# A change to a kernel

A Trainium2 kernel in Tile for eight cores. Each change is traced through the code before it is run; then its result is given, and at the end why.

## The inputs

From the reference program:

~~~python
D_MODEL = 1024
BATCH = 1
SEQ = 1024
DEPTH = 1
D_MIX = D_MODEL
DIL_HEAD_DIM = 64
DIL_HEADS = (D_MIX // 2) // DIL_HEAD_DIM
DIL_WIDTH = DIL_HEADS * DIL_HEAD_DIM
DIL_BRANCHES = ((128, 1), (512, 4), (2048, 16))
MLA_NOPE = 128
MLA_ROPE = 64
MLA_QK_DIM = MLA_NOPE + MLA_ROPE
MLA_V_DIM = 128
MLA_HEADS = (D_MIX - DIL_WIDTH) // MLA_V_DIM
MLA_WIDTH = MLA_HEADS * MLA_V_DIM
MLA_Q_RANK = 256
MLA_KV_RANK = 128
ROPE_BASE = 10000.0
REL_BUCKETS = 32
REL_MAX_DIST = 2048
D_FF = 2816
FFN_RESID = 0.5
Q_BLOCK = 128
EPS = 1e-6
IN_COLS = 3 * DIL_WIDTH + MLA_Q_RANK + MLA_KV_RANK + MLA_ROPE
kernel_name = "hymba_dilated_mla_macaron"
_drawn_inputs = setup_float32
def setup_float32(seed: int = 0) -> dict:
    key = jax.random.key(0)
    ks = jax.random.split(key, 24)
    f32 = jnp.float32
    def w(k, shape, fan_in):
        return jax.random.normal(k, (DEPTH,) + shape, f32) * fan_in ** -0.5
    def g(k, dim):
        return 1.0 + 0.02 * jax.random.normal(k, (DEPTH, dim), f32)
    return {
        "x": jax.random.normal(ks[0], (BATCH, SEQ, D_MODEL), f32),
        "ffn1_norm": g(ks[1], D_MODEL),
        "ffn1_w_gate": w(ks[2], (D_MODEL, D_FF), D_MODEL),
        "ffn1_w_up": w(ks[3], (D_MODEL, D_FF), D_MODEL),
        "ffn1_w_down": w(ks[4], (D_FF, D_MODEL), D_FF),
        "mix_norm": g(ks[5], D_MODEL),
        "w_in": w(ks[6], (D_MODEL, IN_COLS), D_MODEL),
        "dil_q_norm": g(ks[7], DIL_HEAD_DIM),
        "dil_k_norm": g(ks[8], DIL_HEAD_DIM),
        "rel_bias": 0.2 * jax.random.normal(ks[9], (DIL_HEADS, REL_BUCKETS), f32),
        "mla_q_a_norm": g(ks[10], MLA_Q_RANK),
        "mla_w_q_b": w(ks[11], (MLA_Q_RANK, MLA_HEADS * MLA_QK_DIM), MLA_Q_RANK),
        "mla_kv_a_norm": g(ks[12], MLA_KV_RANK),
        "mla_w_kv_b": w(ks[13], (MLA_KV_RANK, MLA_HEADS * (MLA_NOPE + MLA_V_DIM)), MLA_KV_RANK),
        "mla_q_norm": g(ks[14], MLA_QK_DIM),
        "mla_k_norm": g(ks[15], MLA_QK_DIM),
        "out_norm_dil": g(ks[16], DIL_WIDTH),
        "out_norm_mla": g(ks[17], MLA_WIDTH),
        "w_out": w(ks[18], (D_MIX, D_MODEL), D_MIX),
        "ffn2_norm": g(ks[19], D_MODEL),
        "ffn2_w_gate": w(ks[20], (D_MODEL, D_FF), D_MODEL),
        "ffn2_w_up": w(ks[21], (D_MODEL, D_FF), D_MODEL),
        "ffn2_w_down": w(ks[22], (D_FF, D_MODEL), D_FF),
    }
def setup_float32(seed=0):
    import zlib
    import numpy as np
    out = dict(_drawn_inputs(seed))
    spreads = {}
    factors = {'ffn1_norm': 4.865,
     'dil_q_norm': 5.832,
     'dil_k_norm': 6.389,
     'mla_q_a_norm': 5.551,
     'mla_kv_a_norm': 3.82,
     'mla_q_norm': 6.075,
     'mla_k_norm': 6.414,
     'out_norm_dil': 107.705,
     'out_norm_mla': 113.059,
     'ffn2_norm': 27.362,
     'rel_bias': 3.199}
    for name, (base, spread) in spreads.items():
        noise = np.random.default_rng([zlib.crc32(name.encode()), seed]).standard_normal(out[name].shape)
        drawn = base * np.exp(spread * noise) if base else spread * noise
        out[name] = __import__('jax').numpy.asarray(drawn.astype(out[name].dtype))
    for name, factor in factors.items():
        out[name] = (out[name] * factor).astype(out[name].dtype)
    return out
def setup_inputs():
    return {k: jnp.asarray(v).astype(jnp.bfloat16) for k, v in setup_float32(0).items()}
~~~

## The kernel

This version passes the check below. Parts that the changes do not touch are left out, as marked.

~~~python
import math
import ml_dtypes
import numpy as np
from concourse import bass, mybir
BF = mybir.dt.bfloat16
F16 = mybir.dt.float16
F32 = mybir.dt.float32
AF = mybir.ActivationFunctionType
ALU = mybir.AluOpType
AX = mybir.AxisListType
EPS = 1e-6
NEG = -30000.0
G = [list(range(8))]
def input_shard_spec():
    return {
        "x": (None, "core_a", None),
        "ffn1_w_gate": (None, None, ("core_b", "hbm")),
        "ffn1_w_up": (None, None, ("core_b", "hbm")),
        "ffn1_w_down": (None, ("core_b", "hbm"), None),
        "rel_bias": (("core_a", "core_b", "hbm"), None),
    }
def _bucket(dist):
    max_exact = 16
    d = np.maximum(dist, 1).astype(np.float32)
    large = max_exact + (np.log(d / max_exact) / np.log(2048 / max_exact) * 16).astype(np.int32)
    large = np.minimum(large, 31)
    return np.where(dist < max_exact, dist, large).astype(np.int32)
def _tables():
    i = np.arange(1152)
    d = 1023 - i
    dc = np.maximum(d, 0)
    mult = (dc <= 128).astype(int) + ((dc % 4 == 0) & (dc <= 512)) + (dc % 16 == 0)
# ... lines 33 to 42 left out
        pos = 128 * b2 + 16 * s + 8 * j + u8
# ... lines 44 to 47 left out
        pos = (128 * (p // 16) + 16 * c + p % 16).astype(np.float32)
# ... lines 49 to 54 left out
    jsel = np.zeros((64, 2, 128), np.float32)
# ... lines 56 to 59 left out
def kernel(tc, ins, outs):
    nc = tc.nc
    out = outs[0]
    PE, V, S, P, SY = nc.tensor, nc.vector, nc.scalar, nc.gpsimd, nc.sync
# ... lines 64 to 72 left out
    def after(ins, on, sync=False):
        tc.add_manual_dep(ins.ins, on.ins.name, mybir.DependencyInfo(mybir.DependencyClass.Sync if sync else mybir.DependencyClass.NoSync, mybir.DependencyReason.DATA))
        return ins
    last_tab = [None]
    def tab(ins):
        if last_tab[0] is not None:
            after(ins, last_tab[0])
        last_tab[0] = ins
        return ins
    from contextlib import ExitStack
    with ExitStack() as st:
        cst = st.enter_context(tc.sbuf_pool(name="cst", bufs=1))
        wk = st.enter_context(tc.sbuf_pool(name="wk", bufs=2))
        big = st.enter_context(tc.sbuf_pool(name="big", bufs=1))
        dram = st.enter_context(tc.tile_pool(name="dram", bufs=1, space=bass.MemoryType.DRAM))
        def bt(shape, off, name, dt=BF):
            return big.tile(shape, dt, name=name, offset=off)
        HF = F16
# ... lines 91 to 103 left out
        w_out = bt([128, 8, 1024], 0, "w_out")
# ... lines 105 to 108 left out
        identb = cst.tile([128, 128], BF, name="identb")
        SY.dma_start(out=xh[:, 0, :], in_=xr[:, 0])
        SY.dma_start(out=identb[:], in_=c_id[:, :])
        for b in range(1, 4):
            SY.dma_start(out=xh[:, b, :], in_=xr[:, b])
        nrm1 = cst.tile([8, 128], BF, name="nrm1")
        S.dma_start(out=nrm1[:], in_=ins["ffn1_norm"][0:1, :].rearrange("o (k p) -> (o k) p", p=128))
        tab(S.preload_act_table_set("natural_log_exp_and_others"))
        epsT = cst.tile([128, 1], F32, name="epsT")
        V.memset(epsT[:], EPS)
        nrm = cst.tile([32, 128], BF, name="nrm")
# ... lines 120 to 122 left out
        for lo, hi in ((0, 256), (256, 512), (512, 640)):
            SY.dma_start(out=wg[:, :, lo:hi], in_=wgd[:, :, lo:hi])
            SY.dma_start(out=wu[:, :, lo:hi], in_=wud[:, :, lo:hi])
        SY.dma_start(out=wl[:, :, 0:64], in_=wgd[:, :, 640:704])
        SY.dma_start(out=wl[:, :, 64:128], in_=wud[:, :, 640:704])
        def rows(name, r0, k, w=128, lo=0):
            SY.dma_start(out=nrm[r0:r0 + k, 0:w], in_=ins[name][0:1, lo:lo + k * w].rearrange("o (k p) -> (o k) p", p=w))
        rows("mix_norm", 0, 8)
# ... lines 131 to 139 left out
        rb = cst.tile([34, 1], BF, name="rb")
        P.memset(rb[:], 1.0)
        SY.dma_start(out=rb[0:32, :], in_=ins["rel_bias"][:, :].rearrange("o n -> n o"))
        oh = bt([34, 1152], 0, "oh", F16)
        SY.dma_start(out=oh[:], in_=c_oh[:, :])
        wdd = ins["ffn1_w_down"][0]
        SY.dma_start(out=wd[:, 0:5, :], in_=wdd[0:640, :].rearrange("(k p) f -> p k f", p=128))
        SY.dma_start(out=wd[64:128, 5, :], in_=wdd[640:704, :])
        P.memset(wd[0:64, 5, :], 0.0)
        P.memset(h1[0:64, 5, :], 0.0)
        esel = cst.tile([128, 4, 128], HF, name="esel")
        SY.dma_start(out=esel[:], in_=c_esel[:, :, :])
        jsel = cst.tile([64, 2, 128], F32, name="jsel")
        SY.dma_start(out=jsel[:], in_=c_jsel[:, :, :])
        nhalf = cst.tile([128, 1], F32, name="nhalf")
        P.memset(nhalf[:], -0.5)
        maskt = cst.tile([128, 256], HF, name="maskt")
        SY.dma_start(out=maskt[:], in_=c_mask[bass.ds(pid & 1, 1), :, :].rearrange("o p f -> (o p) f"))
        rope = cst.tile([128, 64], F32, name="rope")
        SY.dma_start(out=rope[:], in_=c_rope[bass.ds(pid, 1), :, :].rearrange("o p f -> (o p) f"))
        rg = cst.tile([128, 2, 64], BF, name="rg")
        SY.dma_start(out=rg[:, 0, :], in_=ins["mla_q_norm"][0:1, 128:192].partition_broadcast(128))
        SY.dma_start(out=rg[:, 1, :], in_=ins["mla_k_norm"][0:1, 128:192].partition_broadcast(128))
        wid = ins["w_in"][0].rearrange("(k p) f -> p k f", p=128)
        for lo, hi in ((1536, 1984), (0, 512), (512, 1024), (1024, 1536)):
            SY.dma_start(out=w_in[:, :, lo:hi], in_=wid[:, :, lo:hi])
        SY.dma_start(out=w_qb[:], in_=ins["mla_w_q_b"][0].rearrange("(k p) f -> p k f", p=128))
        SY.dma_start(out=w_kvb[:], in_=ins["mla_w_kv_b"][0])
# ... lines 168 to 170 left out
        CH = [(0, 512), (512, 512), (1024, 512), (1536, 512), (2048, 512), (2560, 256)]
        offs = [53248, 69632, 86016, 102400, 118784, 135168]
        g2, u2w = {}, {}
        last_pre, gate_on = [None], [None]
        def pre(ins):
            if last_pre[0] is not None:
                after(ins, last_pre[0])
            if gate_on[0] is not None:
                after(ins, gate_on[0], True)
            last_pre[0] = ins
        def load_g(i):
            lo, n = CH[i]
            g2[i] = bt([128, 8, n], offs[i], f"g2_{i}")
            pre(SY.dma_start(out=g2[i][:], in_=g2d[:, :, lo:lo + n]))
        def load_u(i):
            lo, n = CH[i]
            u2w[i] = bt([128, 8, n], offs[i] + 16 * n, f"u2_{i}")
            pre(SY.dma_start(out=u2w[i][:], in_=u2d[:, :, lo:lo + n]))
        wd2k = {}
        def load_d(i, off, n=4):
            a = bt([128, n, 1024], off, f"wd2_{i}")
            pre(SY.dma_start(out=a[:], in_=d2d[:, 4 * i:4 * i + n, :]))
            for k in range(n):
                wd2k[4 * i + k] = a[:, k, :]
        load_g(0)
        def rsq(dst, src, dim, bias):
            tab(S.activation(out=dst, in_=src, func=AF.Ln, scale=1.0 / dim, bias=bias))
            tab(S.activation(out=dst, in_=dst, func=AF.Exp, scale=-0.5))
        ident = cst.tile([128, 128], F16, name="ident")
        gT1 = cst.tile([128, 8], F32, name="gT1")
        gT = cst.tile([128, 32], F32, name="gT")
        ps = tc.psum_pool(name="ps1", bufs=1, reuse_waits="tile")
        with ps as pp:
            V.tensor_copy(ident[:], identb[:])
            gps = pp.tile([128, 8], BF, name="gps", tag="tp", bufs=2)
            PE.transpose(gps[:], nrm1[:], identb[0:8, 0:8])
            V.tensor_copy(gT1[:], gps[:])
            rx = cst.tile([128, 4], F32, name="rx")
            sx = cst.tile([128, 4], F32, name="sx")
            xn, tps = [], []
            def nrm_x(b):
                if b % 2 == 0:
                    junk = wk.tile([128, 1024], BF, name="junk", bufs=1)
                    S.activation(out=junk[:], in_=xh[:, b, :], func=AF.Square, accum_out=sx[:, b:b + 1])
                else:
                    junk2 = wk.tile([128, 1024], BF, name="junk2", bufs=1)
# ... lines 217 to 220 left out
                tp = pp.tile([128, 8, 128], HF, name="tp", tag="tp", bufs=2)
                for k in range(8):
                    PE.transpose(tp[:, k, :], t[:, 128 * k:128 * (k + 1)], ident[:])
                tps.append(tp)
            def ev_x(b):
                tp, bs = tps[b], slice(128 * b, 128 * (b + 1))
                nv = 5
                V.tensor_tensor(out=xT[:, 0:nv, bs], in0=tp[:, 0:nv], in1=gT1[:, 0:nv].unsqueeze(2).to_broadcast([128, nv, 128]), op=ALU.mult)
                for k in range(nv, 8):
                    S.activation(out=xT[:, k, bs], in_=tp[:, k], func=AF.Copy, scale=gT1[:, k:k + 1])
            nrm_x(0); nrm_x(1); ev_x(0); ev_x(1)
            pgu = [[pp.tile([128, 512], F32, name="pg", tag="A", bufs=4) for _ in range(2)] for _ in range(2)]
            def gu_half(m, h):
                for w, t in ((wg, pgu[m][0]), (wu, pgu[m][1])):
                    for k in range(8):
                        PE.matmul(t[:, 256 * h:256 * (h + 1)], w[:, k, 128 * m:128 * (m + 1)], xT[:, k, 256 * h:256 * (h + 1)], start=k == 0, stop=k == 7)
# ... lines 237 to 242 left out
            def prep_a():
                gps = pp.tile([128, 32], BF, name="gps", tag="tp", bufs=2)
                PE.transpose(gps[:], nrm[:], identb[0:32, 0:32])
                V.tensor_copy(gT[:], gps[:])
                gd = cst.tile([64, 1], F32, name="gd")
                V.scalar_tensor_tensor(out=gd[:], in0=gT[0:64, 27:28], scalar=-0.125, in1=gT[0:64, 28:29], op0=ALU.mult, op1=ALU.mult)
                gn = cst.tile([128, 1], F32, name="gn")
                V.scalar_tensor_tensor(out=gn[:], in0=gT[:, 29:30], scalar=192 ** -0.5, in1=gT[:, 30:31], op0=ALU.mult, op1=ALU.mult)
                return gd, gn
            tb = cst.tile([128, 1024], F16, name="tb")
            def prep_tb():
                rbb = wk.tile([34, 128], BF, name="rbb", bufs=1)
                V.tensor_copy(rbb[:], rb[:].to_broadcast([34, 128]))
                gdr = dram.tile([128, 1152], F16, name="gdr")
                grow = bt([128, 1152], 4096, "grow", F16)
                for c in range(3):
                    cs = slice(384 * c, 384 * (c + 1))
                    pb = pp.tile([128, 384], F32, name="pb", tag="B", bufs=2)
# ... lines 261 to 265 left out
            rt = cst.tile([128, 2, 2, 64], F32, name="rt")
            def prep_rope():
                cosb, sinb = rope[:, 0:32], rope[:, 32:64]
                for i, sc in ((0, 192 ** -0.5), (1, 1.0)):
                    V.scalar_tensor_tensor(out=rt[:, i, 0, 0:32], in0=rg[:, i, 0:32], scalar=sc, in1=cosb, op0=ALU.mult, op1=ALU.mult)
                    V.scalar_tensor_tensor(out=rt[:, i, 0, 32:64], in0=rg[:, i, 32:64], scalar=sc, in1=cosb, op0=ALU.mult, op1=ALU.mult)
                    V.scalar_tensor_tensor(out=rt[:, i, 1, 0:32], in0=rg[:, i, 32:64], scalar=-sc, in1=sinb, op0=ALU.mult, op1=ALU.mult)
                    V.scalar_tensor_tensor(out=rt[:, i, 1, 32:64], in0=rg[:, i, 0:32], scalar=sc, in1=sinb, op0=ALU.mult, op1=ALU.mult)
            for m in range(5):
                if m < 2:
                    pg, pu = pgu[m]
                else:
                    pg = pp.tile([128, 512], F32, name="pg", tag="A", bufs=4)
                    pu = pp.tile([128, 512], F32, name="pu", tag="A", bufs=4)
# ... lines 280 to 282 left out
                sg = wk.tile([128, 512], HF, name="sg")
# ... lines 284 to 290 left out
            pg = pp.tile([128, 512], F32, name="pg", tag="A", bufs=4)
            for k in range(8):
                PE.matmul(pg[:], wl[:, k, :], xT[:, k, :], start=k == 0, stop=k == 7)
            sg = wk.tile([128, 512], HF, name="sg")
# ... lines 295 to 298 left out
            CP = [(0, 512), (512, 256), (768, 256)]
            x1 = cst.tile([128, 1024], F32, name="x1")
            with tc.collective(replica_groups=G, shared_outs=[r_[:] for r_ in rcv], sems=3) as cc:
                for c, (lo, w) in enumerate(CP):
                    cs = slice(lo, lo + w)
                    for b in range(4):
                        pd = pp.tile([128, 512], F32, name="pd", tag="B", bufs=2)
# ... lines 306 to 308 left out
                    inc = cc.remote_dma_broadcast_einops(rcv[c][:], snd[c][:], remote_sem=cc.sems[c], rearrange="R (S u) b f -> S (R u) b f", sizes={"u": 16})
                    cc.wait_inc(cc.sems[c], inc, acquire=[rcv[c][:]])
            hT = cst.tile([128, 8, 128], HF, name="hT", tag="hT")
            ss1 = cst.tile([128, 2], F32, name="ss1")
            px = [None, None]
            hp = None
            for c, (lo, w) in enumerate(CP):
                if c < 2:
                    hp = pp.tile([128, 4, 128], F32, name="hp", tag="A", bufs=4)
                    px[c] = pp.tile([128, 512], F32, name="px", tag="B", bufs=2)
# ... lines 319 to 327 left out
                if c != 1:
                    i = min(c, 1)
                    junk = wk.tile([128, 1024], BF, name="junk", bufs=1)
# ... lines 331 to 334 left out
            E = cst.tile([128, 3], F32, name="E")
            eE = cst.tile([128, 3], F32, name="eE")
# ... lines 337 to 339 left out
            def proj(lo, n):
                t = pp.tile([128, 512], F32, name="pj", tag="A", bufs=4)
                for k in range(8):
                    PE.matmul(t[:, 0:n], hT[:, k, :], w_in[:, k, lo:lo + n], start=k == 0, stop=k == 7)
                return t
# ... lines 345 to 359 left out
            OT = bt([128, 8, 128], o, "OT", HF); o += 2048
            with tc.collective(replica_groups=G, shared_outs=[rD[:], vD[:], rB[:], q1[:], k1[:], vM[:]], sems=6) as cc:
                pm = proj(1536, 448)
                cn = wk.tile([128, 384], HF, name="cn", bufs=1)
                V.tensor_copy(cn[:], pm[:, 0:384])
                sl = wk.tile([128, 3], F32, name="sl")
                for i, (lo, hi) in enumerate(((0, 256), (256, 384), (384, 448))):
                    junk = wk.tile([128, 1024], BF, name="junk", bufs=1)
                    S.activation(out=junk[:, 0:hi - lo], in_=pm[:, lo:hi], func=AF.Square, accum_out=sl[:, i:i + 1])
                pe_k = wk.tile([128, 64], F32, name="pe_k", bufs=1)
                S.copy(pe_k[:], pm[:, 384:448])
                def dil_sq(t):
                    sq = wk.tile([128, 512], F32, name="dsq", bufs=1)
                    S.activation(out=sq[:], in_=t[:], func=AF.Square)
                    s8 = wk.tile([128, 8], F32, name="s8")
                    V.tensor_reduce(out=s8[:], in_=sq[:].rearrange("p (h c) -> p h c", h=8), axis=AX.X, op=ALU.add)
                    rsq(s8[:], s8[:], 64, eE[:, 0:1])
                    return s8
                def dil_norm(t, s8):
                    qn = wk.tile([128, 512], HF, name="qn", tag="qn")
                    V.tensor_tensor(out=qn[:].rearrange("p (h c) -> p h c", h=8), in0=t[:].rearrange("p (h c) -> p h c", h=8), in1=s8[:].unsqueeze(2).to_broadcast([128, 8, 64]), op=ALU.mult)
                    return qn
                def dil_tr(qn):
                    tq = pp.tile([64, 8, 128], HF, name="tp", tag="tp", bufs=2)
                    for hh in range(8):
                        PE.transpose(tq[:, hh, :], qn[:, 64 * hh:64 * (hh + 1)], ident[:])
                    return tq
                tpq = proj(0, 512)
                tp = pp.tile([128, 3, 128], HF, name="tp", tag="tp", bufs=2)
                for k in range(3):
                    PE.transpose(tp[:, k, :], cn[:, 128 * k:128 * (k + 1)], ident[:])
                cT = wk.tile([128, 3, 128], HF, name="cT", bufs=1)
# ... lines 392 to 396 left out
                R2 = cst.tile([128, 2], F32, name="R2")
                tab(S.activation(out=R2[:], in_=E[:, 0:2], func=AF.Ln))
                tab(S.activation(out=R2[:], in_=R2[:], func=AF.Exp, scale=-0.5))
                pq = [pp.tile([128, 384], F32, name="pq", tag="B", bufs=2) for _ in range(2)]
                pk = [pp.tile([128, 512], F32, name="pkv", tag="A", bufs=4) for _ in range(2)]
# ... lines 402 to 407 left out
                rho = cst.tile([128, 3], F32, name="rho")
# ... lines 409 to 413 left out
                u1 = wk.tile([128, 64], F32, name="u1", bufs=1)
                u2 = wk.tile([128, 64], F32, name="u2", bufs=1)
# ... lines 416 to 419 left out
                s4 = wk.tile([128, 4], F32, name="s4")
                for hh in range(4):
                    junk = wk.tile([128, 1024], BF, name="junk", bufs=1)
                    S.activation(out=junk[:, 0:192], in_=pq[hh // 2][:, 192 * (hh % 2):192 * (hh % 2) + 192], func=AF.Square, accum_out=s4[:, hh:hh + 1])
                rsq(s4[:], s4[:], 192, eE[:, 2:3])
                qf = wk.tile([128, 4, 192], HF, name="qf", bufs=1)
                t1 = wk.tile([128, 4, 64], F32, name="t1", bufs=1)
                t2 = wk.tile([128, 4, 64], F32, name="t2", bufs=1)
# ... lines 428 to 439 left out
                s4k = wk.tile([128, 4], F32, name="s4k")
                for hh in range(4):
                    junk = wk.tile([128, 1024], BF, name="junk", bufs=1)
# ... lines 443 to 453 left out
                inc = cc.remote_dma_broadcast_einops(rD[:], sD[:], remote_sem=cc.sems[0], rearrange="R p S f -> S p R f")
                cc.wait_inc(cc.sems[0], inc, acquire=[rD[:]])
                S.activation(out=sV[:].rearrange("p s f -> p (s f)"), in_=tv[:], func=AF.Copy, scale=R2[:, 0:1])
                inc = cc.remote_dma_broadcast_einops(vD[:], sV[:], remote_sem=cc.sems[1], rearrange="R (b u) S f -> S (R u) b f", sizes={"u": 16})
                cc.wait_inc(cc.sems[1], inc, acquire=[vD[:]])
                tq1 = pp.tile([128, 4, 128], HF, name="tp", tag="tp", bufs=2)
                for hh in range(4):
                    PE.transpose(tq1[:, hh, :], qf[:, hh, 0:128], ident[:])
                kf = wk.tile([128, 4, 192], HF, name="kf", bufs=1)
                rkp = wk.tile([128, 4], F32, name="rkp", bufs=1)
# ... lines 464 to 469 left out
                tq2 = pp.tile([64, 4, 128], HF, name="tp", tag="tp", bufs=2)
# ... lines 471 to 476 left out
                tk2 = pp.tile([64, 4, 128], HF, name="tp", tag="tp", bufs=2)
# ... lines 478 to 480 left out
                tk1 = pp.tile([128, 4, 128], HF, name="tp", tag="tp", bufs=2)
                for hh in range(4):
                    PE.transpose(tk1[:, hh, :], kf[:, hh, 0:128], ident[:])
                V.tensor_copy(sA[:, :, 64:192].rearrange("p (h j) f -> p h j f", j=2), tk1[:].unsqueeze(2).to_broadcast([128, 4, 2, 128]))
                for c in range(2):
                    kv = pk[c][:].rearrange("p (h c) -> p h c", h=2)
                    S.activation(out=sA[:, 4 * c:4 * c + 4, 192:320].rearrange("p (h j) f -> p h j f", j=2), in_=kv[:, :, 128:256].unsqueeze(2).to_broadcast([128, 2, 2, 128]), func=AF.Copy, scale=R2[:, 1:2])
                inc = cc.remote_dma_broadcast_einops(rB[:], sB[:], remote_sem=cc.sems[2], rearrange="R p S f -> S p R f")
                cc.wait_inc(cc.sems[2], inc, acquire=[rB[:]])
                inc = cc.remote_dma_broadcast_einops(q1[:], sA[:, :, 0:64], remote_sem=cc.sems[3], rearrange="R p S f -> S p R f")
                cc.wait_inc(cc.sems[3], inc, acquire=[q1[:]])
                inc = cc.remote_dma_broadcast_einops(k1[:], sA[:, :, 64:192], remote_sem=cc.sems[4], rearrange="R p S f -> S p R f")
                cc.wait_inc(cc.sems[4], inc, acquire=[k1[:]])
                inc = cc.remote_dma_broadcast_einops(vM[:], sA[:, :, 192:320], remote_sem=cc.sems[5], rearrange="R (b u) S f -> S (R u) b f", sizes={"u": 16})
                cc.wait_inc(cc.sems[5], inc, acquire=[vM[:]])
        with tc.psum_pool(name="ps2", bufs=1, reuse_waits="tile") as pp, \
             tc.collective(replica_groups=G, shared_outs=[Od[:], Om[:]], sems=2) as cc:
            cnt = [0]
            last_o = [None]
            def softmax_pv(Sp, n, vt, vw, dest, nm, sc):
                i = cnt[0] % 3
                cnt[0] += 1
                l = wk.tile([128, 1], F32, name="l")
                pb = bt([128, 1024], 40960 + 2048 * i, f"Pb{cnt[0]}", HF)
                tab(S.activation(out=pb[:, 0:n], in_=Sp[:, 0:n], func=AF.Exp, bias=nm[:], scale=sc, accum_out=l[:]))
                rl = wk.tile([128, 1], F32, name="rl")
                V.reciprocal(rl[:], l[:])
                kb = n // 128
                tp = pp.tile([128, 8, 128], HF, name="tp", tag="tp", bufs=2)
                for k in range(kb):
                    PE.transpose(tp[:, k, :], pb[:, 128 * k:128 * (k + 1)], ident[:])
                pt = bt([128, 8, 128], 47104 + 2048 * i, f"PT{cnt[0]}", HF)
                V.tensor_copy(pt[:, 0:kb, :], tp[:, 0:kb, :])
                po = pp.tile([128, 128], F32, name="po", tag="po", bufs=2)
                for k in range(kb):
                    PE.matmul(po[:, 0:vw], pt[:, k, :], vt[:, k, :], start=k == 0, stop=k == kb - 1)
                last_o[0] = S.activation(out=dest, in_=po[:, 0:vw], func=AF.Copy, scale=rl[:])
            dq = rD[:].rearrange("c s (w b u) -> c w b s u", w=2, b=8)
            qD = bt([64, 8, 128], 145408, "qD", HF)
            for i in (6, 4, 2, 0):
                P.tensor_copy(qD[:, i:i + 2, :].rearrange("c b (s u) -> c b s u", u=16), dq[:, 0, i:i + 2])
            k1v = k1[:].rearrange("c s (b u) -> c b s u", u=16)
            k2v = rB[:, :, 64:192].rearrange("c s (b u) -> c b s u", u=16)
            q1c = bt([128, 4, 128], 137216, "q1c", HF)
            q2c = bt([64, 4, 128], 138240, "q2c", HF)
            P.tensor_copy(q1c[:].rearrange("c q (s w) -> c q s w", w=16), q1[:].rearrange("c s (q w) -> c q s w", w=16))
            P.tensor_copy(q2c[:].rearrange("c q (s w) -> c q s w", w=16), rB[:, :, 0:64].rearrange("c s (q w) -> c q s w", w=16))
            def dil_block(i):
                n = 128 * (i + 1)
                Sp = pp.tile([128, 1024], F32, name="Sp", tag="S", bufs=2)
                for lo in range(0, n, 512):
                    w = min(512, n - lo)
                    kbs = slice(lo // 128, (lo + w) // 128)
                    PE.matmul(Sp[:, lo:lo + w], qD[:, i, :], dq[:, 1, kbs], start=True, stop=True)
                nm = wk.tile([128, 1], F32, name="nm")
                x0 = 896 - 128 * i
                V.tensor_tensor_reduce(out=Sp[:, 0:n], in0=Sp[:, 0:n], in1=tb[:, x0:x0 + n], scale=1.0, scalar=3.0e38, op0=ALU.add, op1=ALU.min, accum_out=nm[:])
                softmax_pv(Sp, n, vD, 64, oD[:, i, :], nm, -1.0)
            def mla_block(qq):
                n = 256 * (qq + 1)
                Sp = pp.tile([128, 1024], F32, name="Sp", tag="S", bufs=2)
                for lo in range(0, n, 512):
                    w = min(512, n - lo)
                    kbs = slice(lo // 128, (lo + w) // 128)
                    last = lo + w == n
                    PE.matmul(Sp[:, lo:lo + w], q1c[:, qq, :], k1v[:, kbs], start=True, stop=False)
                    PE.matmul(Sp[:, lo:lo + w], q2c[:, qq, :], k2v[:, kbs], start=False, stop=not last)
                    if last:
                        PE.matmul(Sp[:, n - 256:n], ident[:], maskt[:], start=False, stop=True)
                nm = wk.tile([128, 1], F32, name="nm")
                V.tensor_reduce(out=nm[:], in_=Sp[:, 0:n], axis=AX.X, op=ALU.max, negate=True)
                softmax_pv(Sp, n, vM, 128, oM[:, qq, :], nm, 1.0)
            dil_block(7); dil_block(6); dil_block(5)
            gate_on[0] = last_o[0]
            wod = ins["w_out"][0].rearrange("(k p) f -> p k f", p=128)
            pre(SY.dma_start(out=w_out[:, 0:4], in_=wod[:, 0:4]))
            pre(SY.dma_start(out=w_out[:, 4:8], in_=wod[:, 4:8]))
            load_u(2)
            mla_block(3); dil_block(4); dil_block(3); mla_block(2)
            dil_block(2); dil_block(1); dil_block(0)
            inc = cc.remote_dma_broadcast_einops(Od[:], oD[:], remote_sem=cc.sems[0], rearrange="R (S u) b f -> S (b u) R f", sizes={"u": 16})
            cc.wait_inc(cc.sems[0], inc, acquire=[Od[:]])
            mla_block(1)
            gate_on[0] = last_o[0]
            load_g(3)
            mla_block(0)
            inc = cc.remote_dma_broadcast_einops(Om[:], oM[:], remote_sem=cc.sems[1], rearrange="R (S w) q f -> S (q w) R f", sizes={"w": 16})
            cc.wait_inc(cc.sems[1], inc, acquire=[Om[:]])
        with tc.psum_pool(name="ps3", bufs=1, reuse_waits="tile") as pp:
            omv = Om[:].rearrange("p (h j) f -> p j h f", j=2)
            tp = pp.tile([128, 4, 128], HF, name="tp", tag="tp", bufs=2)
            for k in range(4):
                PE.transpose(tp[:, k, :], Od[:, 2 * k:2 * k + 2, :].rearrange("p r f -> p (r f)"), ident[:])
            V.tensor_tensor(out=OT[:, 0:4, :], in0=tp[:], in1=gT[:, 16:20].unsqueeze(2).to_broadcast([128, 4, 128]), op=ALU.mult)
            junk = wk.tile([128, 1024], BF, name="junk", bufs=1)
            rd = wk.tile([128, 1], F32, name="ssd")
            S.activation(out=junk[:, 0:512], in_=Od[:].rearrange("p r f -> p (r f)"), func=AF.Square, accum_out=rd[:])
            rsq(rd[:], rd[:], 512, epsT[:])
            yd = []
            for c in range(2):
                cs = slice(512 * c, 512 * (c + 1))
                py = pp.tile([128, 512], F32, name="py", tag="A", bufs=4)
                for k in range(4):
                    PE.matmul(py[:], OT[:, k, :], w_out[:, k, cs], start=k == 0, stop=k == 3)
                V.scalar_tensor_tensor(out=x1[:, cs], in0=py[:], scalar=rd[:], in1=x1[:, cs], op0=ALU.mult, op1=ALU.add)
            tp = pp.tile([128, 4, 2, 64], HF, name="tp", tag="tp", bufs=2)
            for hh in range(4):
                for j in range(2):
                    PE.transpose(tp[:, hh, j, :], omv[:, j, hh], ident[0:64, 0:64])
            for hh in range(4):
                V.tensor_scalar(out=OT[:, 4 + hh, :].rearrange("p (b j u) -> p j b u", b=8, j=2), in0=tp[:, hh].rearrange("p j (b u) -> p j b u", u=8), scalar1=gT[:, 20 + hh:21 + hh], scalar2=None, op0=ALU.mult)
            ssm = wk.tile([64, 2], F32, name="ssm")
            for j in range(2):
                junk = wk.tile([128, 1024], BF, name="junk", bufs=1)
                gate_on[0] = S.activation(out=junk[0:64, 0:512].rearrange("p (h f) -> p h f", h=4), in_=omv[:, j], func=AF.Square, accum_out=ssm[:, j:j + 1])
            load_u(3); load_g(4); load_u(4); load_g(5); load_u(5)
            load_d(0, 16384); load_d(1, 24576); load_d(2, 32768); load_d(3, 143360); load_d(4, 151552); load_d(5, 159744, 2)
            prm = pp.tile([128, 1], F32, name="prm", tag="tp", bufs=2)
            for j in range(2):
                PE.matmul(prm[:], jsel[:, j, :], ssm[:, j:j + 1], start=j == 0, stop=j == 1)
            rm = wk.tile([128, 1], F32, name="rm")
            rsq(rm[:], prm[:], 512, epsT[:])
            tab(S.preload_act_table_set("silu_and_others"))
            x2b = cst.tile([128, 1024], HF, name="x2b", tag="x1b")
            ss2 = cst.tile([128, 2], F32, name="ss2")
            hT2 = cst.tile([128, 8, 128], HF, name="hT2", tag="hT")
            for c in range(2):
                cs = slice(512 * c, 512 * (c + 1))
                py = pp.tile([128, 512], F32, name="py", tag="A", bufs=4)
                for k in range(4, 8):
                    PE.matmul(py[:], OT[:, k, :], w_out[:, k, cs], start=k == 4, stop=k == 7)
                V.scalar_tensor_tensor(out=x2b[:, cs], in0=py[:], scalar=rm[:], in1=x1[:, cs], op0=ALU.mult, op1=ALU.add)
                junk = wk.tile([128, 1024], BF, name="junk", bufs=1)
                S.activation(out=junk[:, 0:512], in_=x2b[:, cs], func=AF.Square, accum_out=ss2[:, c:c + 1])
                tp = pp.tile([128, 4, 128], HF, name="tp", tag="tp", bufs=2)
                for k in range(4):
                    PE.transpose(tp[:, k, :], x2b[:, 512 * c + 128 * k:512 * c + 128 * (k + 1)], ident[:])
                V.tensor_tensor(out=hT2[:, 4 * c:4 * c + 4, :], in0=tp[:], in1=gT[:, 8 + 4 * c:12 + 4 * c].unsqueeze(2).to_broadcast([128, 4, 128]), op=ALU.mult)
            r2 = wk.tile([128, 1], F32, name="ss2s")
            V.tensor_tensor(out=r2[:], in0=ss2[:, 0:1], in1=ss2[:, 1:2], op=ALU.add)
            P.tensor_scalar(out=r2[:], in0=r2[:], scalar1=1.0 / 1024, scalar2=EPS, op0=ALU.mult, op1=ALU.add)
            P.tensor_tensor(out=r2[:], in0=r2[:], in1=nhalf[:], op=ALU.pow)
            h2T = bt([128, 22, 128], 163840, "h2T")
            for i, (lo, n) in enumerate(CH):
                pg = pp.tile([128, 512], F32, name="pg", tag="A", bufs=4)
                pu = pp.tile([128, 512], F32, name="pu", tag="A", bufs=4)
                for w, t in ((g2[i], pg), (u2w[i], pu)):
                    for k in range(8):
                        PE.matmul(t[:, 0:n], hT2[:, k, :], w[:, k, :], start=k == 0, stop=k == 7)
                sg = wk.tile([128, 512], HF, name="sg")
                tab(S.activation(out=sg[:, 0:n], in_=pg[:, 0:n], func=AF.Silu, scale=r2[:]))
                h2 = wk.tile([128, 512], BF, name="h2", tag="qn")
                V.scalar_tensor_tensor(out=h2[:, 0:n], in0=pu[:, 0:n], scalar=r2[:], in1=sg[:, 0:n], op0=ALU.mult, op1=ALU.mult)
                tp = pp.tile([128, 4, 128], BF, name="tp", tag="tp", bufs=2)
                nb = n // 128
                for k in range(nb):
                    PE.transpose(tp[:, k, :], h2[:, 128 * k:128 * (k + 1)], identb[:])
                V.tensor_copy(h2T[:, lo // 128:lo // 128 + nb, :], tp[:, 0:nb, :])
            ov = out[0].rearrange("(b p) f -> p b f", b=8)
            FP = [(0, 384), (384, 256), (640, 256), (896, 128)]
            fin, fo = [], 0
            for c, (lo, w) in enumerate(FP):
                fin.append(bt([128, 8, w], fo, f"fin{c}")); fo += 16 * w
            with tc.collective(replica_groups=G, shared_outs=[f_[:] for f_ in fin], sems=4) as cc:
                for c, (lo, w) in enumerate(FP):
                    cs = slice(lo, lo + w)
                    py = pp.tile([128, 512], F32, name="py", tag="B", bufs=2)
                    for k in range(22):
                        PE.matmul(py[:, 0:w], h2T[:, k, :], wd2k[k][:, cs], start=k == 0, stop=k == 21)
                    yo = cst.tile([128, w], BF, name=f"yo{c}")
                    V.scalar_tensor_tensor(out=yo[:], in0=py[:, 0:w], scalar=0.5, in1=x2b[:, cs], op0=ALU.mult, op1=ALU.add)
                    inc = cc.remote_dma_broadcast_einops(fin[c][:], yo[:], remote_sem=cc.sems[c], repeat="R (b u) f -> S (R u) b f", sizes={"u": 16})
                    cc.wait_inc(cc.sems[c], inc, acquire=[fin[c][:]])
                    SY.dma_start(out=ov[:, :, cs], in_=fin[c][:])
~~~

## The check

Each version is built for the chip and then run in the instruction-level simulator with its race detector on. The run must end, and the outputs must be finite and agree with the reference within bounds. A version can fail by a data race, a semaphore race, a deadlock, NaN or inf, wrong values, a read of memory that it has not written, or a refusal by the build. The simulator fills memory that was never written with NaN and refuses most reads of bytes that still belong to an earlier tile. Tile gives a tile its slot at its first write; tiles of one tag take their slots in the order in which the code first writes them, while other ready work may be reordered; a deadlock over slots is found when the kernel is built. The race detector takes semaphore waits and drains, with what follows from them, as order. Queue order serves between TensorE's matmuls and transposes, except in the row-tile case below; on another engine it does not order a compute instruction's write after an earlier compute instruction's read, whatever the distance. It also counts as data races, when nothing orders them, two engines on one PSUM bank and 32-partition quadrant, reads included; two matmuls from different row tiles of one tiling mode into one bank and quadrant; and two Pool instructions in which different Q7 cores both read or both write the same 16 partitions, the cores being counted from each operand's start partition. A wait on an engine's compute instruction covers its earlier compute instructions. Most reads of SBUF or PSUM bytes last written under another tensor's name are refused, padding included.

## Change 1, to the kernel above

~~~diff
--- before.py
+++ after.py
@@ -79,6 +79,18 @@
             after(ins, last_tab[0])
         last_tab[0] = ins
         return ins
+    class Seq:
+        def __init__(self, eng):
+            self.eng, self.last = eng, None
+        def __getattr__(self, name):
+            f = getattr(self.eng, name)
+            def g(*a, **k):
+                ins = f(*a, **k)
+                if self.last is not None:
+                    after(ins, self.last)
+                self.last = ins
+                return ins
+            return g
     from contextlib import ExitStack
     with ExitStack() as st:
         cst = st.enter_context(tc.sbuf_pool(name="cst", bufs=1))
@@ -193,9 +205,9 @@
             for k in range(n):
                 wd2k[4 * i + k] = a[:, k, :]
         load_g(0)
-        def rsq(dst, src, dim, bias):
-            tab(S.activation(out=dst, in_=src, func=AF.Ln, scale=1.0 / dim, bias=bias))
-            tab(S.activation(out=dst, in_=dst, func=AF.Exp, scale=-0.5))
+        def rsq(dst, src, dim, bias, eng=S):
+            tab(eng.activation(out=dst, in_=src, func=AF.Ln, scale=1.0 / dim, bias=bias))
+            tab(eng.activation(out=dst, in_=dst, func=AF.Exp, scale=-0.5))
         ident = cst.tile([128, 128], F16, name="ident")
         gT1 = cst.tile([128, 8], F32, name="gT1")
         gT = cst.tile([128, 32], F32, name="gT")
@@ -495,26 +507,8 @@
                 cc.wait_inc(cc.sems[5], inc, acquire=[vM[:]])
         with tc.psum_pool(name="ps2", bufs=1, reuse_waits="tile") as pp, \
              tc.collective(replica_groups=G, shared_outs=[Od[:], Om[:]], sems=2) as cc:
-            cnt = [0]
             last_o = [None]
-            def softmax_pv(Sp, n, vt, vw, dest, nm, sc):
-                i = cnt[0] % 3
-                cnt[0] += 1
-                l = wk.tile([128, 1], F32, name="l")
-                pb = bt([128, 1024], 40960 + 2048 * i, f"Pb{cnt[0]}", HF)
-                tab(S.activation(out=pb[:, 0:n], in_=Sp[:, 0:n], func=AF.Exp, bias=nm[:], scale=sc, accum_out=l[:]))
-                rl = wk.tile([128, 1], F32, name="rl")
-                V.reciprocal(rl[:], l[:])
-                kb = n // 128
-                tp = pp.tile([128, 8, 128], HF, name="tp", tag="tp", bufs=2)
-                for k in range(kb):
-                    PE.transpose(tp[:, k, :], pb[:, 128 * k:128 * (k + 1)], ident[:])
-                pt = bt([128, 8, 128], 47104 + 2048 * i, f"PT{cnt[0]}", HF)
-                V.tensor_copy(pt[:, 0:kb, :], tp[:, 0:kb, :])
-                po = pp.tile([128, 128], F32, name="po", tag="po", bufs=2)
-                for k in range(kb):
-                    PE.matmul(po[:, 0:vw], pt[:, k, :], vt[:, k, :], start=k == 0, stop=k == kb - 1)
-                last_o[0] = S.activation(out=dest, in_=po[:, 0:vw], func=AF.Copy, scale=rl[:])
+            PEq, Vq, Sq = Seq(PE), Seq(V), Seq(S)
             dq = rD[:].rearrange("c s (w b u) -> c w b s u", w=2, b=8)
             qD = bt([64, 8, 128], 145408, "qD", HF)
             for i in (6, 4, 2, 0):
@@ -525,97 +519,144 @@
             q2c = bt([64, 4, 128], 138240, "q2c", HF)
             P.tensor_copy(q1c[:].rearrange("c q (s w) -> c q s w", w=16), q1[:].rearrange("c s (q w) -> c q s w", w=16))
             P.tensor_copy(q2c[:].rearrange("c q (s w) -> c q s w", w=16), rB[:, :, 0:64].rearrange("c s (q w) -> c q s w", w=16))
-            def dil_block(i):
-                n = 128 * (i + 1)
-                Sp = pp.tile([128, 1024], F32, name="Sp", tag="S", bufs=2)
+            order = [(0, 7), (0, 6), (0, 5), (1, 3), (0, 4), (0, 3), (1, 2), (0, 2), (0, 1), (0, 0), (1, 1), (1, 0)]
+            NB = len(order)
+            Sps, nms, pbs, ls, tps, pts, pos = ({} for _ in range(7))
+            blk = lambda x: (256 if order[x][0] else 128) * (order[x][1] + 1)
+            def st_qk(x):
+                mla, i = order[x]
+                n = blk(x)
+                Sps[x] = Sp = pp.tile([128, 1024], F32, name="Sp", tag="S", bufs=3)
                 for lo in range(0, n, 512):
                     w = min(512, n - lo)
                     kbs = slice(lo // 128, (lo + w) // 128)
-                    PE.matmul(Sp[:, lo:lo + w], qD[:, i, :], dq[:, 1, kbs], start=True, stop=True)
-                nm = wk.tile([128, 1], F32, name="nm")
-                x0 = 896 - 128 * i
-                V.tensor_tensor_reduce(out=Sp[:, 0:n], in0=Sp[:, 0:n], in1=tb[:, x0:x0 + n], scale=1.0, scalar=3.0e38, op0=ALU.add, op1=ALU.min, accum_out=nm[:])
-                softmax_pv(Sp, n, vD, 64, oD[:, i, :], nm, -1.0)
-            def mla_block(qq):
-                n = 256 * (qq + 1)
-                Sp = pp.tile([128, 1024], F32, name="Sp", tag="S", bufs=2)
-                for lo in range(0, n, 512):
-                    w = min(512, n - lo)
-                    kbs = slice(lo // 128, (lo + w) // 128)
+                    if not mla:
+                        PEq.matmul(Sp[:, lo:lo + w], qD[:, i, :], dq[:, 1, kbs], start=True, stop=True)
+                        continue
                     last = lo + w == n
-                    PE.matmul(Sp[:, lo:lo + w], q1c[:, qq, :], k1v[:, kbs], start=True, stop=False)
-                    PE.matmul(Sp[:, lo:lo + w], q2c[:, qq, :], k2v[:, kbs], start=False, stop=not last)
+                    PEq.matmul(Sp[:, lo:lo + w], q1c[:, i, :], k1v[:, kbs], start=True, stop=False)
+                    PEq.matmul(Sp[:, lo:lo + w], q2c[:, i, :], k2v[:, kbs], start=False, stop=not last)
                     if last:
-                        PE.matmul(Sp[:, n - 256:n], ident[:], maskt[:], start=False, stop=True)
-                nm = wk.tile([128, 1], F32, name="nm")
-                V.tensor_reduce(out=nm[:], in_=Sp[:, 0:n], axis=AX.X, op=ALU.max, negate=True)
-                softmax_pv(Sp, n, vM, 128, oM[:, qq, :], nm, 1.0)
-            dil_block(7); dil_block(6); dil_block(5)
-            gate_on[0] = last_o[0]
-            wod = ins["w_out"][0].rearrange("(k p) f -> p k f", p=128)
-            pre(SY.dma_start(out=w_out[:, 0:4], in_=wod[:, 0:4]))
-            pre(SY.dma_start(out=w_out[:, 4:8], in_=wod[:, 4:8]))
-            load_u(2)
-            mla_block(3); dil_block(4); dil_block(3); mla_block(2)
-            dil_block(2); dil_block(1); dil_block(0)
-            inc = cc.remote_dma_broadcast_einops(Od[:], oD[:], remote_sem=cc.sems[0], rearrange="R (S u) b f -> S (b u) R f", sizes={"u": 16})
-            cc.wait_inc(cc.sems[0], inc, acquire=[Od[:]])
-            mla_block(1)
-            gate_on[0] = last_o[0]
-            load_g(3)
-            mla_block(0)
+                        PEq.matmul(Sp[:, n - 256:n], ident[:], maskt[:], start=False, stop=True)
+            def st_max(x):
+                mla, i = order[x]
+                n, Sp = blk(x), Sps[x]
+                nms[x] = nm = wk.tile([128, 1], F32, name="nm", bufs=6)
+                if mla:
+                    Vq.tensor_reduce(out=nm[:], in_=Sp[:, 0:n], axis=AX.X, op=ALU.max, negate=True)
+                else:
+                    x0 = 896 - 128 * i
+                    Vq.tensor_tensor_reduce(out=Sp[:, 0:n], in0=Sp[:, 0:n], in1=tb[:, x0:x0 + n], scale=1.0, scalar=3.0e38, op0=ALU.add, op1=ALU.min, accum_out=nm[:])
+            def st_exp(x):
+                n = blk(x)
+                ls[x] = wk.tile([128, 1], F32, name="l", bufs=6)
+                pbs[x] = bt([128, 1024], 40960 + 2048 * (x % 3), f"Pb{x}", HF)
+                tab(Sq.activation(out=pbs[x][:, 0:n], in_=Sps[x][:, 0:n], func=AF.Exp, bias=nms[x][:], scale=1.0 if order[x][0] else -1.0, accum_out=ls[x][:]))
+            def st_tr(x):
+                tps[x] = pp.tile([128, 8, 128], HF, name="tp", tag="tp", bufs=1)
+                for k in range(blk(x) // 128):
+                    PEq.transpose(tps[x][:, k, :], pbs[x][:, 128 * k:128 * (k + 1)], ident[:])
+            def st_ev(x):
+                kb = blk(x) // 128
+                pts[x] = bt([128, 8, 128], 47104 + 2048 * (x % 3), f"PT{x}", HF)
+                Vq.tensor_copy(pts[x][:, 0:kb, :], tps[x][:, 0:kb, :])
+                Vq.reciprocal(ls[x][:], ls[x][:])
+            def st_pv(x):
+                vt, vw = (vM, 128) if order[x][0] else (vD, 64)
+                kb = blk(x) // 128
+                pos[x] = pp.tile([128, 128], F32, name="po", tag="po", bufs=1)
+                for k in range(kb):
+                    PEq.matmul(pos[x][:, 0:vw], pts[x][:, k, :], vt[:, k, :], start=k == 0, stop=k == kb - 1)
+            def st_out(x):
+                mla, i = order[x]
+                dest, vw = (oM[:, i, :], 128) if mla else (oD[:, i, :], 64)
+                last_o[0] = Sq.activation(out=dest, in_=pos[x][:, 0:vw], func=AF.Copy, scale=ls[x][:])
+            for x in range(3):
+                st_qk(x)
+                st_max(x)
+                st_exp(x)
+            for x in range(NB):
+                st_tr(x)
+                if x + 3 < NB:
+                    st_qk(x + 3)
+                st_ev(x)
+                if x + 3 < NB:
+                    st_max(x + 3)
+                if x > 0:
+                    st_pv(x - 1)
+                if x + 3 < NB:
+                    st_exp(x + 3)
+                if x > 0:
+                    st_out(x - 1)
+                if x == 3:
+                    gate_on[0] = last_o[0]
+                    wod = ins["w_out"][0].rearrange("(k p) f -> p k f", p=128)
+                    pre(SY.dma_start(out=w_out[:, 0:4], in_=wod[:, 0:4]))
+                    pre(SY.dma_start(out=w_out[:, 4:8], in_=wod[:, 4:8]))
+                    load_u(2)
+                if x == 10:
+                    inc = cc.remote_dma_broadcast_einops(Od[:], oD[:], remote_sem=cc.sems[0], rearrange="R (S u) b f -> S (b u) R f", sizes={"u": 16})
+                    cc.wait_inc(cc.sems[0], inc, acquire=[Od[:]])
+            st_pv(NB - 1)
+            st_out(NB - 1)
             inc = cc.remote_dma_broadcast_einops(Om[:], oM[:], remote_sem=cc.sems[1], rearrange="R (S w) q f -> S (q w) R f", sizes={"w": 16})
             cc.wait_inc(cc.sems[1], inc, acquire=[Om[:]])
         with tc.psum_pool(name="ps3", bufs=1, reuse_waits="tile") as pp:
+            PEq, Vq, Sq = Seq(PE), Seq(V), Seq(S)
             omv = Om[:].rearrange("p (h j) f -> p j h f", j=2)
             tp = pp.tile([128, 4, 128], HF, name="tp", tag="tp", bufs=2)
             for k in range(4):
-                PE.transpose(tp[:, k, :], Od[:, 2 * k:2 * k + 2, :].rearrange("p r f -> p (r f)"), ident[:])
-            V.tensor_tensor(out=OT[:, 0:4, :], in0=tp[:], in1=gT[:, 16:20].unsqueeze(2).to_broadcast([128, 4, 128]), op=ALU.mult)
+                PEq.transpose(tp[:, k, :], Od[:, 2 * k:2 * k + 2, :].rearrange("p r f -> p (r f)"), ident[:])
+            Vq.tensor_tensor(out=OT[:, 0:4, :], in0=tp[:], in1=gT[:, 16:20].unsqueeze(2).to_broadcast([128, 4, 128]), op=ALU.mult)
             junk = wk.tile([128, 1024], BF, name="junk", bufs=1)
             rd = wk.tile([128, 1], F32, name="ssd")
-            S.activation(out=junk[:, 0:512], in_=Od[:].rearrange("p r f -> p (r f)"), func=AF.Square, accum_out=rd[:])
-            rsq(rd[:], rd[:], 512, epsT[:])
-            yd = []
+            Sq.activation(out=junk[:, 0:512], in_=Od[:].rearrange("p r f -> p (r f)"), func=AF.Square, accum_out=rd[:])
+            rsq(rd[:], rd[:], 512, epsT[:], Sq)
+            pyd = []
             for c in range(2):
                 cs = slice(512 * c, 512 * (c + 1))
                 py = pp.tile([128, 512], F32, name="py", tag="A", bufs=4)
                 for k in range(4):
-                    PE.matmul(py[:], OT[:, k, :], w_out[:, k, cs], start=k == 0, stop=k == 3)
-                V.scalar_tensor_tensor(out=x1[:, cs], in0=py[:], scalar=rd[:], in1=x1[:, cs], op0=ALU.mult, op1=ALU.add)
+                    PEq.matmul(py[:], OT[:, k, :], w_out[:, k, cs], start=k == 0, stop=k == 3)
+                Vq.scalar_tensor_tensor(out=x1[:, cs], in0=py[:], scalar=rd[:], in1=x1[:, cs], op0=ALU.mult, op1=ALU.add)
             tp = pp.tile([128, 4, 2, 64], HF, name="tp", tag="tp", bufs=2)
             for hh in range(4):
                 for j in range(2):
-                    PE.transpose(tp[:, hh, j, :], omv[:, j, hh], ident[0:64, 0:64])
+                    PEq.transpose(tp[:, hh, j, :], omv[:, j, hh], ident[0:64, 0:64])
             for hh in range(4):
-                V.tensor_scalar(out=OT[:, 4 + hh, :].rearrange("p (b j u) -> p j b u", b=8, j=2), in0=tp[:, hh].rearrange("p j (b u) -> p j b u", u=8), scalar1=gT[:, 20 + hh:21 + hh], scalar2=None, op0=ALU.mult)
+                Vq.tensor_scalar(out=OT[:, 4 + hh, :].rearrange("p (b j u) -> p j b u", b=8, j=2), in0=tp[:, hh].rearrange("p j (b u) -> p j b u", u=8), scalar1=gT[:, 20 + hh:21 + hh], scalar2=None, op0=ALU.mult)
             ssm = wk.tile([64, 2], F32, name="ssm")
             for j in range(2):
                 junk = wk.tile([128, 1024], BF, name="junk", bufs=1)
-                gate_on[0] = S.activation(out=junk[0:64, 0:512].rearrange("p (h f) -> p h f", h=4), in_=omv[:, j], func=AF.Square, accum_out=ssm[:, j:j + 1])
-            load_u(3); load_g(4); load_u(4); load_g(5); load_u(5)
+                gate_on[0] = Sq.activation(out=junk[0:64, 0:512].rearrange("p (h f) -> p h f", h=4), in_=omv[:, j], func=AF.Square, accum_out=ssm[:, j:j + 1])
+            load_g(3); load_u(3); load_g(4); load_u(4); load_g(5); load_u(5)
             load_d(0, 16384); load_d(1, 24576); load_d(2, 32768); load_d(3, 143360); load_d(4, 151552); load_d(5, 159744, 2)
-            prm = pp.tile([128, 1], F32, name="prm", tag="tp", bufs=2)
-            for j in range(2):
-                PE.matmul(prm[:], jsel[:, j, :], ssm[:, j:j + 1], start=j == 0, stop=j == 1)
-            rm = wk.tile([128, 1], F32, name="rm")
-            rsq(rm[:], prm[:], 512, epsT[:])
-            tab(S.preload_act_table_set("silu_and_others"))
             x2b = cst.tile([128, 1024], HF, name="x2b", tag="x1b")
             ss2 = cst.tile([128, 2], F32, name="ss2")
             hT2 = cst.tile([128, 8, 128], HF, name="hT2", tag="hT")
+            rm = wk.tile([128, 1], F32, name="rm")
+            pys = []
             for c in range(2):
                 cs = slice(512 * c, 512 * (c + 1))
                 py = pp.tile([128, 512], F32, name="py", tag="A", bufs=4)
+                pys.append(py)
                 for k in range(4, 8):
-                    PE.matmul(py[:], OT[:, k, :], w_out[:, k, cs], start=k == 4, stop=k == 7)
-                V.scalar_tensor_tensor(out=x2b[:, cs], in0=py[:], scalar=rm[:], in1=x1[:, cs], op0=ALU.mult, op1=ALU.add)
+                    PEq.matmul(py[:], OT[:, k, :], w_out[:, k, cs], start=k == 4, stop=k == 7)
+                if c == 0:
+                    prm = pp.tile([128, 1], F32, name="prm", tag="tp", bufs=2)
+                    for j in range(2):
+                        PEq.matmul(prm[:], jsel[:, j, :], ssm[:, j:j + 1], start=j == 0, stop=j == 1)
+                    rsq(rm[:], prm[:], 512, epsT[:], Sq)
+                    tab(S.preload_act_table_set("silu_and_others"))
+            for c in range(2):
+                cs = slice(512 * c, 512 * (c + 1))
+                Vq.scalar_tensor_tensor(out=x2b[:, cs], in0=pys[c][:], scalar=rm[:], in1=x1[:, cs], op0=ALU.mult, op1=ALU.add)
+                tp = pp.tile([128, 4, 128], HF, name="tp", tag="tp", bufs=2)
+                for k in range(4):
+                    PEq.transpose(tp[:, k, :], x2b[:, 512 * c + 128 * k:512 * c + 128 * (k + 1)], ident[:])
+                Vq.tensor_tensor(out=hT2[:, 4 * c:4 * c + 4, :], in0=tp[:], in1=gT[:, 8 + 4 * c:12 + 4 * c].unsqueeze(2).to_broadcast([128, 4, 128]), op=ALU.mult)
                 junk = wk.tile([128, 1024], BF, name="junk", bufs=1)
                 S.activation(out=junk[:, 0:512], in_=x2b[:, cs], func=AF.Square, accum_out=ss2[:, c:c + 1])
-                tp = pp.tile([128, 4, 128], HF, name="tp", tag="tp", bufs=2)
-                for k in range(4):
-                    PE.transpose(tp[:, k, :], x2b[:, 512 * c + 128 * k:512 * c + 128 * (k + 1)], ident[:])
-                V.tensor_tensor(out=hT2[:, 4 * c:4 * c + 4, :], in0=tp[:], in1=gT[:, 8 + 4 * c:12 + 4 * c].unsqueeze(2).to_broadcast([128, 4, 128]), op=ALU.mult)
             r2 = wk.tile([128, 1], F32, name="ss2s")
             V.tensor_tensor(out=r2[:], in0=ss2[:, 0:1], in1=ss2[:, 1:2], op=ALU.add)
             P.tensor_scalar(out=r2[:], in0=r2[:], scalar1=1.0 / 1024, scalar2=EPS, op0=ALU.mult, op1=ALU.add)
@@ -641,12 +682,13 @@
             fin, fo = [], 0
             for c, (lo, w) in enumerate(FP):
                 fin.append(bt([128, 8, w], fo, f"fin{c}")); fo += 16 * w
+            PEq = Seq(PE)
             with tc.collective(replica_groups=G, shared_outs=[f_[:] for f_ in fin], sems=4) as cc:
                 for c, (lo, w) in enumerate(FP):
                     cs = slice(lo, lo + w)
                     py = pp.tile([128, 512], F32, name="py", tag="B", bufs=2)
                     for k in range(22):
-                        PE.matmul(py[:, 0:w], h2T[:, k, :], wd2k[k][:, cs], start=k == 0, stop=k == 21)
+                        PEq.matmul(py[:, 0:w], h2T[:, k, :], wd2k[k][:, cs], start=k == 0, stop=k == 21)
                     yo = cst.tile([128, w], BF, name=f"yo{c}")
                     V.scalar_tensor_tensor(out=yo[:], in0=py[:, 0:w], scalar=0.5, in1=x2b[:, cs], op0=ALU.mult, op1=ALU.add)
                     inc = cc.remote_dma_broadcast_einops(fin[c][:], yo[:], remote_sem=cc.sems[c], repeat="R (b u) f -> S (R u) b f", sizes={"u": 16})
~~~

### Trace

1. Hunks in order.
 - `Seq`: chains each wrapped engine's instructions through `after` (NoSync).
 - `rsq`: gains `eng`.
 - ps2: `softmax_pv`, `dil_block` and `mla_block` become seven stage functions run three blocks ahead. Tag "S" 2→3 buffers, "tp" 2→1, "po" 2→1; "nm" and "l" get 6 slots; "rl" goes. `load_g(3)` moves to ps3, and the Od broadcast moves to `x == 10`.
 - ps3: PE, V and S are chained; both second-half `py` tiles are live together; prm's matmuls sit between them; the Square of x2b follows the transposes.
 - Final matmuls: chained through a new `Seq(PE)`.

2. Names. `__init__` sets `self.eng`, so `__getattr__` runs only for builder methods, and `g` returns the instruction, which `tab` needs. Seven dictionaries are unpacked into seven names. `tps` rebinds the list that `nrm_x` and `ev_x` close over, but `pos`, `tps` and the rest are bound in ps2; `nrm_x(0); nrm_x(1); ev_x(0); ev_x(1)` run in ps1. No later call is printed.

3. PSUM space. "S" is 1024 fp32 = 4096 B = 2 banks, times 3 = 6. "tp" is 8·128·2 = 2048 B = 1 bank. "po" is 512 B, padded to 1 bank. The sum is 8 of 8, which fits exactly. ps3 stays at 2 (tp) + 4 (A) + 2 (B) = 8.

4. SBUF growth is four more slots each of two [128,1] tiles, less two of "rl". The total cannot be formed from the printed lines, and the growth is small.

5. First trips. The prologue does qk, max, exp for blocks 0, 1, 2 into the three S slots, Pb at 40960, 43008, 45056. At x=0 PE does tr(0), then qk(3) in block 0's S slot, whose last reader is exp(0), already ahead on S. V does ev(0), reciprocal(0), max(3); S does exp(3) over Pb0's bytes, whose reader tr(0) comes earlier in the code. At x=1 PE does tr(1), qk(4), pv(0); S does exp(4), out(0).

6. Can the chains and single slots make a cycle? At general x:
 - tr(x) needs exp(x), issued three trips earlier, and the tp slot freed by ev(x-1), earlier on V.
 - qk(x+3) needs exp(x).
 - ev(x) needs tr(x) and PT x-3 freed by pv(x-3).
 - max(x+3) needs qk(x+3), which precedes pv(x-1) on PE, so no V work waits for later PE work.
 - pv(x-1) needs ev(x-1) and the po slot, freed by out(x-2), put on S in trip x-1.
 - exp(x+3) needs max(x+3); out(x-1) needs pv(x-1) and reciprocal(x-1).
 Every arrow points to an earlier line in the code, and the chains follow code order as well, as does `tab`'s. No cycle exists.

7. Last trips. At x=8, x+3=11 is the last valid block; at x=9, 10 and 11 the guards skip qk, max and exp. Trip 11 does tr(11), ev(11), pv(10), out(10), and the tail does pv(11) and out(11). All twelve blocks are finished.

8. Is the Od broadcast early? At x=10 out(9) has been traced. Dilated blocks are at x = 0, 1, 2, 4, 5, 7, 8, 9, so all eight columns of oD have been written under its name. oM is filled by x = 3, 6, 10, 11, and its broadcast follows `st_out(NB - 1)`. Both precede their sends.

9. New same-engine hazard: `l` is now read by S in out(x) as `scale=ls[x][:]`, and its slot is rewritten by S in exp(x+6). Queue order alone does not cover a write after a read. Follow it: pv(x+1) writes the only po slot, so it waits for out(x). It lies on PE in trip x+2, ahead of qk(x+6) in trip x+3. max(x+6) waits for qk(x+6), and exp(x+6) waits for max(x+6). For x=0 that reads out(0) → pv(1) → qk(6) → max(6) → exp(6). The reuse is ordered even if no direct S-to-S wait is placed.

10. `Vq.reciprocal(ls[x][:], ls[x][:])` in place: exp(x)'s accumulator wrote the tile under that name, V reads and writes it in one instruction, and out(x) on S reads it afterwards, a cross-engine dependency that Tile tracks. fp32 in SBUF is legal for V, and the value equals the former `rl`.

11. `nm`: max(x+6) on V overwrites what exp(x) read on S. qk(x+3) waited for exp(x), and qk(x+6) is later on PE, so max(x+6) stands behind it.

12. PSUM banks. The Trainium skill's PSUM page says that accesses by two engines to one bank and quadrant collide, reads included. Each tile here starts in its own bank or bank pair: V's in-place `tensor_tensor_reduce` follows its matmuls, and exp follows max. S reading one Sp while PE fills another touches different banks. The K=64 operands qD, q2c and dq start at partition 0 as the K=128 ones do, and the accumulation order q1c, q2c, ident within a bank is unchanged.

13. Do NoSync edges replace a needed semaphore? The Trainium skill's VectorE page warns that a same-engine read-after-write needs one. In Seq the adjacent S pairs with such a dependency are Square→Ln and Ln→Exp on `rd`. `tab` already laid a NoSync edge over each in-place Ln→Exp pair, and Tile tracks the data dependency separately, so the edge adds order rather than removing a wait. The adjacent V pairs in ps2 and ps3 carry no read-after-write: ev and reciprocal, x1 halves, x2b then hT2 through PE.

14. Loads. At x=3 `last_o[0]` is out(2), the dilated block 5, as before, so w_out and u2_2 have the same gate. g2_3 at 102400–110592 is loaded later, behind the Om Square gate, and ahead of `load_u(3)`. FFN reads `g2[3]` after that. `pre` keeps one forward chain on SY, and no gate waits on a later load.

15. ps3 tags. "tp" in first-write order: Od transposes, omv transposes, prm, x2b c0, x2b c1. prm needs the Od tile, freed by V's OT write; x2b c0 needs the omv tile, freed by four `tensor_scalar`; x2b c1 needs prm, freed by the Ln of `rm`. All are traced earlier. "A": two first-half `py` and two second-half, four slots, so the live pair fits; the FFN's pg and pu take the first two once x1 is updated.

16. ps3 chains. PE: Od transposes, py c0, c1, omv transposes, second-half c0, prm, second-half c1, x2b transposes. V: OT low, x1, x1, OT high, x2b c0, hT2 c0, x2b c1, hT2 c1. S: Od Square, Ln, Exp, two omv Squares, Ln, Exp. prm needs ssm from S, which waits only on Om; x2b c0 needs `rm`, behind prm. No engine stands behind a later consumer. The x2b Square now follows the transposes in the code but still writes ss2 before `r2` reads it, and `junk` slots keep code order.

17. The final `PEq`: 22 matmuls per chunk, then the next. "B" has two slots, and chunk 2 waits for chunk 0's V read, which depends only on chunk 0. Lines left out (the offsets of Od, Om, oD and others) are not touched.

18. Weighing: no certain fault and no possible one survived. The riskiest new access is S's rewrite of the `l` slot after S's own read, closed by `tag="po", bufs=1`, which puts out(x) ahead of pv(x+1) and so of exp(x+6). The remaining doubt is the exact PSUM fill and how the builder schedules the dense chains. The forecast is a pass.

Verdict before the run: it passes the check (chance of passing: 82 in 100).

### Result

The version passed the check.

## Why change 1 passed

A near version deadlocked:

~~~text
concourse.bass_interp.DeadlockException: Deadlock detected!
Tile l_913 (needed by I-915, InstActivation from kernel.py::88) is waiting for a slot of tag 'l' (without tag= or offset=, a tile's tag is its name) of pool 'wk' (bufs=3); all of that tag's slots are held by l_874, l_882, l_890.
Tile po_959 (needed by I-960, InstMatmult from kernel.py::88) is waiting for a slot of tag 'po' (without tag= or offset=, a tile's tag is its name) of pool 'ps2' (bufs=1); all of that tag's slots are held by po_932.
If the tiles on a line above must be live at the same time, raise bufs= for their tag or give some of them another tag.
[cut]
~~~

From that version to this one:

~~~diff
--- before.py
+++ after.py
@@ -542,5 +542,5 @@
                 mla, i = order[x]
                 n, Sp = blk(x), Sps[x]
-                nms[x] = nm = wk.tile([128, 1], F32, name="nm", bufs=3)
+                nms[x] = nm = wk.tile([128, 1], F32, name="nm", bufs=6)
                 if mla:
                     Vq.tensor_reduce(out=nm[:], in_=Sp[:, 0:n], axis=AX.X, op=ALU.max, negate=True)
@@ -550,5 +550,5 @@
             def st_exp(x):
                 n = blk(x)
-                ls[x] = wk.tile([128, 1], F32, name="l", bufs=3)
+                ls[x] = wk.tile([128, 1], F32, name="l", bufs=6)
                 pbs[x] = bt([128, 1024], 40960 + 2048 * (x % 3), f"Pb{x}", HF)
                 tab(Sq.activation(out=pbs[x][:, 0:n], in_=Sps[x][:, 0:n], func=AF.Exp, bias=nms[x][:], scale=1.0 if order[x][0] else -1.0, accum_out=ls[x][:]))
~~~

The near version broke at slot tag "l". In each trip `st_exp(x + 3)` takes an `l` slot, and `st_out(x - 1)`, traced after it, is the last reader of an older one. `Sq` chains S in that order, so exp(x+3) must not need a slot that out(x-1) or a later out frees. The newest block whose slot has been freed by then is x-2, so five slots is the least by this count, and `bufs=6` exceeds it. Four would already fail, by the same count (not run).

The near version had `bufs=3`: exp(3) in trip 0 wants the slot of block 0, freed by out(0) in trip 1, which the chain puts behind exp(3). The message fits. `l_913` waits with `l_874`, `l_882`, `l_890` held, likely blocks 3 and 0 to 2. `po_959` waits on `po_932`, likely pv(1) behind out(0), through `bufs=1`.

The rule comes from the message (a tile waits until a slot of its tag is released) and from the code's chain order. The two versions also differ in `nm`, but the `nm` slot of max(x+3) there needs only exp(x), traced three trips earlier, so three slots suffice by the printed lines (not run alone).

The build found the cycle, so no program of that version reaches a chip.

The trace in hindsight. The forecast was right, but the decisive slot check was missing. Step 6 concludes "No cycle exists" from a list without the `l` slot; its conclusion holds, since with six slots exp(x+3) needs out(x-3), traced in trip x-2.

Step 9 looked at `l` only as a write after a read; its order is sound: out(0), pv(1) in trip 2, qk(6) in trip 3. Step 18 names `tag="po", bufs=1` as the closing line; for the deadlock it is `bufs=6` on `l`.

Step 13 is false: "the adjacent S pairs with such a dependency are Square→Ln and Ln→Exp on `rd`"; the Ln→Exp pair on `rm` is one too. Step 16's "which waits only on Om" is too narrow: `Sq` also puts the omv Squares behind Od's Square, Ln and Exp, all traced earlier, so no cycle follows.

Step 18's doubts about the PSUM fill and the dense chains are settled by the pass. Step 4's SBUF total and step 12's start partition of `dq`, a view of `rD`, depend on left-out lines; the pass shows no fault there.

To carry over. When a software pipeline with a forced engine order issues a later block's stage before an older block's last read, count for each tag how many tiles are live at that issue point. Every slot it needs must be freed by an instruction that the chains do not put behind that issue point.
